# A change to a kernel

A Trainium2 kernel in Tile. Each change is traced through the code before it is run; then its result is given, and at the end why.

## The inputs

From the reference program:

~~~python
D_MODEL = 2048
BATCH = 1
SEQ = 512
DEPTH = 2
CTX_LEN = 256
GRID_W = 64
EPS = 1e-6
NEG = -1e30
N_MOD = 3
A_HEADS = 4
A_DK = 128
A_DV = 128
A_WIDTH = A_HEADS * A_DV
B_HEADS = 4
B_DH = 128
B_WIDTH = B_HEADS * B_DH
C_Q_HEADS = 8
C_KV_HEADS = 2
C_DH = 128
C_WIDTH = C_Q_HEADS * C_DH
MIX_WIDTH = A_WIDTH + B_WIDTH + C_WIDTH
CHUNK = 64
CONV_WIDTH = 3
ATTN_BLOCK = 128
WINDOW = 128
ROPE_BASE = 10000.0
ROPE_AXIS_DIM = C_DH // 2
PROJ_LAYOUT = (
    ('a_q', A_HEADS * A_DK), ('a_f_fwd', A_HEADS * A_DK), ('a_f_bwd', A_HEADS * A_DK),
    ('a_i', A_WIDTH), ('a_gate', A_WIDTH),
    ('b_q', B_WIDTH), ('b_k', B_WIDTH), ('b_v', B_WIDTH), ('b_o', B_WIDTH),
    ('b_gates', 4 * B_HEADS), ('b_z', B_WIDTH),
    ('c_q', C_WIDTH), ('c_k', C_KV_HEADS * C_DH), ('c_v', C_KV_HEADS * C_DH), ('c_z', C_WIDTH),
)
PROJ_WIDTH = 3 * A_HEADS * A_DK + 2 * A_WIDTH + 5 * B_WIDTH + 4 * B_HEADS + 2 * C_WIDTH + 2 * C_KV_HEADS * C_DH
_drawn_inputs = setup_inputs
def setup_inputs(seed: int = 0) -> dict:
    key = jax.random.key(seed)
    ks = jax.random.split(key, 16)
    nrm = jax.random.normal
    x = nrm(ks[0], (BATCH, SEQ, D_MODEL), jnp.float32)
    c = nrm(ks[1], (BATCH, D_MODEL), jnp.float32)
    ctx = nrm(ks[2], (BATCH, CTX_LEN, D_MODEL), jnp.float32)
    c_ctx = nrm(ks[3], (D_MODEL,), jnp.float32)
    w_mod = nrm(ks[4], (DEPTH, D_MODEL, N_MOD * D_MODEL), jnp.float32) * D_MODEL ** -0.5
    b_mod = 0.02 * nrm(ks[5], (DEPTH, N_MOD * D_MODEL), jnp.float32)
    g_pre = 1.0 + 0.05 * nrm(ks[6], (DEPTH, D_MODEL), jnp.float32)
    g_post = 1.0 + 0.05 * nrm(ks[7], (DEPTH, D_MODEL), jnp.float32)
    w_in = nrm(ks[8], (DEPTH, D_MODEL, PROJ_WIDTH), jnp.float32) * D_MODEL ** -0.5
    hgrn_lb_logits = nrm(ks[9], (DEPTH, 2 * A_HEADS * A_DK), jnp.float32)
    mlstm_conv_w = nrm(ks[10], (DEPTH, CONV_WIDTH, 2 * B_WIDTH), jnp.float32) * CONV_WIDTH ** -0.5
    i_bias = 0.1 * nrm(ks[11], (DEPTH, 2, 1, B_HEADS), jnp.float32)
    f_bias = 3.0 + 3.0 * jax.random.uniform(ks[12], (DEPTH, 2, 1, B_HEADS), jnp.float32)
    mlstm_gate_bias = jnp.concatenate([i_bias, f_bias], axis=2).reshape(DEPTH, 4 * B_HEADS)
    attn_sink = nrm(ks[13], (DEPTH, C_Q_HEADS), jnp.float32)
    w_out = nrm(ks[14], (DEPTH, MIX_WIDTH, D_MODEL), jnp.float32) * MIX_WIDTH ** -0.5
    return {'x': x, 'c': c, 'ctx': ctx, 'c_ctx': c_ctx, 'w_mod': w_mod, 'b_mod': b_mod,
            'g_pre': g_pre, 'g_post': g_post, 'w_in': w_in, 'hgrn_lb_logits': hgrn_lb_logits,
            'mlstm_conv_w': mlstm_conv_w, 'mlstm_gate_bias': mlstm_gate_bias,
            'attn_sink': attn_sink, 'w_out': w_out}
def setup_inputs(seed=0):
    import zlib
    import numpy as np
    out = dict(_drawn_inputs(seed))
    spreads = {}
    factors = {'hgrn_lb_logits': 4.815, 'attn_sink': 8.0}
    for name, (base, spread) in spreads.items():
        noise = np.random.default_rng([zlib.crc32(name.encode()), seed]).standard_normal(out[name].shape)
        drawn = base * np.exp(spread * noise) if base else spread * noise
        out[name] = jnp.asarray(drawn.astype(out[name].dtype))
    for name, factor in factors.items():
        out[name] = (out[name] * factor).astype(out[name].dtype)
    return out
~~~

## The kernel

This version passes the check below. Parts that the changes do not touch are left out, as marked.

~~~python
from contextlib import ExitStack
import numpy as np
import concourse.bass as bass
import concourse.tile as tile
from concourse import mybir
F32 = mybir.dt.float32
F32R = mybir.dt.float32r
I32 = mybir.dt.int32
AF = mybir.ActivationFunctionType
ALU = mybir.AluOpType
AX = mybir.AxisListType
P = 128
D = 2048
KT = 16
NL = 512
NC = 256
NT = NL + NC
XW = NL + 2 + NC
CO = NL + 2
DEPTH = 2
# ... lines 21 to 23 left out
COLP = [0, 128, 256, 384, CO, CO + 128]
COLN = [0, 128, 256, 384, 512, 640]
# ... lines 26 to 39 left out
NAMES = tile_names()
TIDX = {n: i for i, n in enumerate(NAMES)}
LAST_CTX = {"bg"} | {f"{p}{h}" for p in ("af", "ab", "ai", "bk", "bv") for h in range(4)} | {
    "ck0", "ck1", "cv0", "cv1"}
def emit(tc, I, out, cfg=None, dbg=None):
    nc = tc.nc
    cfg = cfg or {}
    layers = cfg.get("layers", DEPTH)
    only = cfg.get("only", None)
    ctx = ExitStack()
# ... lines 50 to 56 stand in the diff
    def sps(n, name):
        return psS.tile([P, 512], F32, tag="s", name=name)[:, 0:n]
    def dump(name, ap):
        if dbg is not None and name in dbg:
            nc.sync.dma_start(dbg[name], ap)
    def cload(name, shape):
        t = const.tile(shape, F32, name="c_" + name)
        nc.sync.dma_start(t, I[name])
        return t
    cc = cload("cc", [P, KT, 2])
# ... lines 67 to 69 left out
    sel = cload("sel", [P, 2])
    ident = cload("ident", [P, P])
    lbl = cload("lbl", [P, DEPTH, 8])
    convw = cload("convw", [P, DEPTH, 8, 3])
    gbias = cload("gbias", [P, DEPTH])
# ... lines 75 to 89 stand in the diff
    lb_mx = const.tile([P, 8], F32, name="lb_mx")
    lb_e = const.tile([P, 2, 8], F32, name="lb_e")
    def emit_lb():
        V.tensor_tensor(out=lb_mx, in0=lbl[:, 0], in1=lbl[:, 1], op=ALU.max)
        for j in range(2):
            V.tensor_tensor(out=lb_e[:, j], in0=lbl[:, j], in1=lb_mx, op=ALU.subtract)
        S.activation(out=lb_e, in_=lb_e, func=AF.Exp)
        V.tensor_tensor(out=lb_mx, in0=lb_e[:, 0], in1=lb_e[:, 1], op=ALU.add)
        V.reciprocal(out=lb_mx, in_=lb_mx)
        for j in range(2):
            V.tensor_tensor(out=lb_e[:, j], in0=lb_e[:, j], in1=lb_mx, op=ALU.mult)
        V.tensor_tensor(out=lbt[:, 0], in0=lb_e[:, 0], in1=lb_e[:, 1], op=ALU.add)
        V.tensor_tensor(out=lbt[:, 0], in0=lbt[:, 0], in1=lb_e[:, 0], op=ALU.subtract)
        V.tensor_scalar(out=lbt[:, 1], in0=lbt[:, 0], scalar1=-1.0, scalar2=1.0,
                        op0=ALU.mult, op1=ALU.add)
    def rsqrt_cols(pool, ss, n, mult, tag):
        r = pool.tile([P, 8], F32, tag=tag + "r", name=tag + "r")[:, 0:n]
# ... lines 107 to 121 stand in the diff
        ps = sps(n, "ssps")
        for j, c in enumerate(cols):
            T.matmul(ps[:, j:j + 1], acc[:, c:c + P], one, start=True, stop=True)
# ... lines 125 to 161 stand in the diff
            T.matmul(p2[:, 2 * j:2 * j + 2], mo[:, j * P:j * P + P], sel, start=True, stop=True)
        f0 = 4 * n
        V.tensor_tensor(out=modt[l][:, f0:f0 + 4, :], in0=p2.rearrange("p (a b) -> p a b", b=2),
                        in1=bmod[:, l, f0:f0 + 4].unsqueeze(2).to_broadcast([P, 4, 2]), op=ALU.add)
        k0 = 4 * (n % 4)
        ks = slice(k0, k0 + 4)
        if n < 4:
            S.copy(out=shh[l][:, ks], in_=modt[l][:, ks])
            V.tensor_tensor(out=shl[l][:, ks], in0=modt[l][:, ks], in1=shh[l][:, ks].bitcast(F32),
                            op=ALU.subtract)
        elif n < 8:
            V.scalar_tensor_tensor(out=gs[l][:, ks], in0=modt[l][:, f0:f0 + 4], scalar=1.0,
                                   in1=gpre[:, l, ks].unsqueeze(2).to_broadcast([P, 4, 2]),
                                   op0=ALU.add, op1=ALU.mult)
        else:
            V.tensor_tensor(out=gg[l][:, ks], in0=modt[l][:, f0:f0 + 4],
# ... lines 178 to 253 stand in the diff
            return up.tile([P, 776], F32, tag="z", name=name, bufs=2)
        def E_(name):
            return up.tile([P, 776], F32, tag="e", name=name, bufs=2)
        def small(tag, n, bufs=2):
            return up.tile([P, n], F32, tag=tag, name=tag, bufs=bufs)
# ... lines 259 to 269 stand in the diff
            for j, (c0, n) in enumerate(((0, NL), (CO, NC))):
                if j == 1 and is_lat(nm):
                    continue
                b = dst[:, NL + j:NL + j + 1]
                if extra is None:
                    V.tensor_scalar(out=dst[:, c0:c0 + n], in0=dst[:, c0:c0 + n], scalar1=b,
                                    scalar2=None, op0=ALU.add)
                else:
                    V.tensor_scalar(out=dst[:, c0:c0 + n], in0=dst[:, c0:c0 + n], scalar1=b,
                                    scalar2=extra, op0=ALU.add, op1=ALU.add)
            return dst
        def width(nm):
            return NL if is_lat(nm) else XW
        def silu_inplace(z, w, mul=None):
            e = E_("sg")
            S.activation(out=e[:, 0:w], in_=z[:, 0:w], func=AF.Sigmoid)
            if mul is None:
                V.tensor_tensor(out=z[:, 0:w], in0=z[:, 0:w], in1=e[:, 0:w], op=ALU.mult)
            else:
                V.scalar_tensor_tensor(out=z[:, 0:w], in0=z[:, 0:w], scalar=mul, in1=e[:, 0:w],
                                       op0=ALU.mult, op1=ALU.mult)
        def to_tokens(src, dst, chunks, width_=P):
# ... lines 292 to 300 left out
        OUTC = [0, 1, 2, 3] if last else ALLC
        nout = len(OUTC)
# ... lines 303 to 312 left out
        def token_norm(tok):
# ... lines 314 to 318 left out
            rs = rsqrt_cols(up, ss[:, 0:nout], nout, 1.0 / 128.0, "tn")
            t3 = tok[:, 0:nout * P].rearrange("p (c w) -> p c w", w=P)
            V.tensor_tensor(out=t3, in0=t3, in1=rs.unsqueeze(2).to_broadcast([P, nout, P]), op=ALU.mult)
        gT = up.tile([P, 2, 6, 4, 4], F32, name="gT")
# ... lines 323 to 335 stand in the diff
                for s0, d0, n in ((CO, 0, NC), (0, NC, NL)):
                    def rd(t, a):
                        x = t[a:a + 32, s0:s0 + n]
# ... lines 339 to 350 left out
            mp, dd, cr = small("gmp", 6, 1), small("gdd", 6, 1), small("gcr", 6, 1)
            V.memset(mp[:, 0:1], 0.0)
            V.tensor_copy(mp[:, 1:6], c3(M_)[:, 0:5, 127])
# ... lines 354 to 367 stand in the diff
                        x = t[r0:r0 + 32, s0:s0 + n]
                        return x[:, ::-1] if rev else x
                    V.tensor_copy(NB[r0:r0 + 32, d0:d0 + n], rd(B_))
                    for q, (src, fn, sc) in enumerate(((A_, AF.Copy, 1.0), (WI, AF.Exp, 1.0),
                                                       (WS, AF.Exp, 1.0), (M_, AF.Exp, -1.0))):
                        S.activation(out=PK[d][32 * q:32 * q + 32, d0:d0 + n], in_=rd(src), func=fn,
                                     scale=sc)
# ... lines 375 to 377 left out
            for d in range(2):
                for g in ((0, 1, 2, 3), (4, 5)):
                    n = len(g)
                    ps = sps(n * P, "gtps")
                    for j, c in enumerate(g):
                        T.transpose(ps[:, j * P:j * P + P], PK[d][:, c * P:c * P + P], ident)
                    V.tensor_copy(gT[:, d, g[0]:g[0] + n],
# ... lines 385 to 412 stand in the diff
                        for i in range(2):
                            for c in range(2):
                                o = i * 512 + slot * 64
                                t0 = i * P + 64 * c
                                T.matmul(lv[64 * c:64 * c + 64, o:o + 64],
# ... lines 418 to 429 stand in the diff
                        V.tensor_copy(v4(km, 0)[:, :, 0], v4(kf)[:, :, 0])
                        V.tensor_copy(v4(km, 0)[:, :, 1], v4(kb)[:, :, 1])
# ... lines 432 to 448 left out
                    for f_ in (ff, fb):
                        V.tensor_tensor(out=tot(f_, 0), in0=tot(f_, 0), in1=tot(f_, 1), op=ALU.mult)
# ... lines 451 to 457 stand in the diff
                            r = slice(64 * a, 64 * a + 64)
                            V.tensor_reduce(out=AT[r, c * P + 64 * a:c * P + 64 * a + 64],
# ... lines 460 to 464 left out
                for j, src in enumerate((kf, kb)):
                    for i in range(2):
                        o = (2 * j + i) * P
                        T.transpose(ps[:, o:o + P], src[:, c0 + i * P:c0 + i * P + P], ident)
                cn = chunks[0] * P
# ... lines 470 to 481 stand in the diff
                if prev is None:
                    V.tensor_copy(dst, ps)
# ... lines 484 to 508 left out
        def conv(z, dst, nm, i):
            segs = ((0, NL),) if is_lat(nm) else ((0, NL), (CO, NC))
# ... lines 511 to 520 left out
        def unit_b(h):
# ... lines 522 to 527 left out
            for nm, dst, i, mul in ((f"bq{h}", q, h, SCALE), (f"bk{h}", k, 4 + h, None)):
                z = evac(nm, proj(nm), Z("zb"))
                conv(z, dst, nm, i)
# ... lines 531 to 537 stand in the diff
                T.matmul(ps, k[:, COLP[c]:COLP[c] + P], q[:, COLP[c]:COLP[c] + P], start=True, stop=True)
                for d in range(2):
                    e = small("dexp", P, 3)
                    S.activation(out=e, in_=bb[d][:, cs], func=AF.Exp, bias=gT[:, d, c, 0, h:h + 1])
                    sg = 1 if d == 0 else -1
# ... lines 543 to 545 left out
            vt = U(2, "bvt")
            zv = evac(f"bv{h}", proj(f"bv{h}"), Z("zv"))
# ... lines 548 to 554 stand in the diff
                for d, order in enumerate((FWD, BWD)):
                    c = order[j]
                    cs = slice(c * P, c * P + P)
                    if c in OUTC:
# ... lines 559 to 562 left out
                        else:
                            p2 = sps(129, "nps2")
# ... lines 565 to 567 left out
                    if j < 5:
# ... lines 569 to 573 left out
                        cn = small(f"C{d}", 129)
# ... lines 575 to 582 left out
            for d in range(2):
                r = rd[:, 6 * d:6 * d + nout]
                den = n3[d][:, 0:nout, 128]
# ... lines 586 to 592 stand in the diff
                                op0=ALU.mult)
                V.scalar_tensor_tensor(out=hs[:, cs], in0=n3[1][:, c, 0:P], scalar=rd[:, 6 + c:7 + c],
# ... lines 595 to 598 left out
            for g in (OUTC[0:4], OUTC[4:6]):
# ... lines 600 to 603 left out
                for j, c in enumerate(g):
                    T.transpose(ps[:, j * P:j * P + P], o[:, COLP[c]:COLP[c] + P], ident)
                cs = slice(g[0] * P, g[0] * P + n)
# ... lines 607 to 616 stand in the diff
            V.tensor_tensor(out=z[:, 0:NL], in0=z[:, 0:NL], in1=cosT, op=ALU.mult)
            V.tensor_tensor(out=z[:, 0:NL], in0=z[:, 0:NL], in1=t[:, 0:NL], op=ALU.add)
        def attend(h, c, qc, kr, vt, loc, dst):
# ... lines 620 to 652 left out
            for j, c in enumerate(blocks):
                T.matmul(ps, vt[:, c * P:c * P + P], pt[:, j * P:j * P + P], start=(j == 0),
                         stop=(j == len(blocks) - 1))
# ... lines 656 to 664 stand in the diff
                t = U(2 + g, f"cvt{g}")
# ... lines 666 to 712 stand in the diff
            if mods:
                emit_mod(*mods.pop(0))
        for h in range(4):
            unit_b(h)
            if mods:
                emit_mod(*mods.pop(0))
# ... lines 719 to 790 stand in the diff
    inv = (np.float32(10000.0) ** (-np.arange(0, 64, 2, dtype=np.float32) / np.float32(64))).astype(np.float32)
    row = (t // 64).astype(np.float32)[:, None] * inv[None]
# ... lines 793 to 811 left out
def win_columns():
# ... lines 813 to 819 left out
    cols = []
    for nm in NAMES:
# ... lines 822 to 831 left out
def host_arrays(x, c, ctx, c_ctx, w_mod, b_mod, g_pre, g_post, w_in, hgrn_lb_logits, mlstm_conv_w,
                mlstm_gate_bias, attn_sink, w_out):
    f = lambda a: np.ascontiguousarray(np.asarray(a))
    a = {}
    xt, ct = np.asarray(x)[0].T, np.asarray(ctx)[0].T
# ... lines 837 to 857 stand in the diff
    a["convw"] = f(cw.transpose(3, 0, 2, 1))
    gb = np.asarray(mlstm_gate_bias)
# ... lines 860 to 864 left out
    sel = np.zeros((P, 2), np.float32)
# ... lines 866 to 873 left out
def kernel(**inputs):
# ... lines 875 to 878 left out
    I = {k: nc.dram_tensor(f"in_{k}", v.shape, mybir.dt.from_np(v.dtype), kind="ExternalInput").ap()
# ... lines 880 to 886 left out
~~~

## The check

Each version is built for the chip and then run in the instruction-level simulator with its race detector on. The run must end, and the outputs must be finite and agree with the reference within bounds. A version can fail by a data race, a semaphore race, a deadlock, NaN or inf, wrong values, a read of memory that it has not written, or a refusal by the build. The simulator fills memory that was never written with NaN and refuses most reads of bytes that still belong to an earlier tile. Tile gives a tile its slot at its first write; tiles of one tag take their slots in the order in which the code first writes them, while other ready work may be reordered; a deadlock over slots is found when the kernel is built. The race detector takes semaphore waits and drains, with what follows from them, as order. Queue order serves between TensorE's matmuls and transposes, except in the row-tile case below; on another engine it does not order a compute instruction's write after an earlier compute instruction's read, whatever the distance. It also counts as data races, when nothing orders them, two engines on one PSUM bank and 32-partition quadrant, reads included; two matmuls from different row tiles of one tiling mode into one bank and quadrant; and two Pool instructions in which different Q7 cores both read or both write the same 16 partitions, the cores being counted from each operand's start partition. A wait on an engine's compute instruction covers its earlier compute instructions. Most reads of SBUF or PSUM bytes last written under another tensor's name are refused, padding included.

## Change 1, to the kernel above

~~~diff
--- before.py
+++ after.py
@@ -50,7 +50,7 @@
     V, S, G, T = nc.vector, nc.scalar, nc.gpsimd, nc.tensor
     const = ctx.enter_context(tc.tile_pool(name="const", bufs=1))
     xp = ctx.enter_context(tc.tile_pool(name="xp", bufs=1))
-    wp = ctx.enter_context(tc.tile_pool(name="wp", bufs=2))
+    wp = ctx.enter_context(tc.tile_pool(name="wp", bufs=4))
     psP = ctx.enter_context(tc.tile_pool(name="psP", bufs=2, space=bass.MemoryType.PSUM))
     psW = ctx.enter_context(tc.tile_pool(name="psW", bufs=1, space=bass.MemoryType.PSUM))
     psS = ctx.enter_context(tc.tile_pool(name="psS", bufs=2, space=bass.MemoryType.PSUM))
@@ -75,15 +75,14 @@
     sink = cload("sink", [P, DEPTH, 8])
     amask = cload("amask", [P, 7, 64])
     cmask = cload("cmask", [P, 2, P])
-    cosT = cload("cosT", [P, NL])
-    sinT = cload("sinT", [P, NL])
     one = const.tile([P, 1], F32, name="one")
     V.memset(one, 1.0)
     rb = const.tile([P, XW], F32, name="rb")
     nsink = const.tile([P, DEPTH, 8], F32, name="nsink")
     V.tensor_scalar(out=nsink, in0=sink, scalar1=-1.0, scalar2=None, op0=ALU.mult)
-    x1d = tc.dram_tile([KT, P, NL], F32, name="x1d")
-    mixd = [tc.dram_tile([KT, P, NT], F32, name=f"mixd{l}") for l in range(DEPTH)]
+    nc.scalar.preload_act_table_set("sigmoid_and_others")
+    x1d = [tc.dram_tile([P, NL], F32, name=f"x1d{k}") for k in range(KT)]
+    mixd = [[tc.dram_tile([P, NT], F32, name=f"mixd{l}_{k}") for k in range(KT)] for l in range(DEPTH)]
     bbd = [tc.dram_tile([8, NT], F32, name=f"bbd{l}") for l in range(DEPTH)]
     crd = [tc.dram_tile([8, 6], F32, name=f"crd{l}") for l in range(DEPTH)]
     lbt = const.tile([P, 2, 8], F32, name="lbt")
@@ -107,15 +106,16 @@
         y = pool.tile([P, 8], F32, tag=tag + "y", name=tag + "y")[:, 0:n]
         t = pool.tile([P, 8], F32, tag=tag + "t", name=tag + "t")[:, 0:n]
         V.tensor_scalar(out=r, in0=ss, scalar1=mult, scalar2=EPS, op0=ALU.mult, op1=ALU.add)
+        h = pool.tile([P, 8], F32, tag=tag + "h", name=tag + "h")[:, 0:n]
+        V.tensor_scalar(out=h, in0=r, scalar1=-0.5, scalar2=None, op0=ALU.mult)
         V.tensor_scalar(out=y.bitcast(I32), in0=r.bitcast(I32), scalar1=1, scalar2=None,
                         op0=ALU.arith_shift_right)
         V.tensor_scalar(out=y.bitcast(I32), in0=y.bitcast(I32), scalar1=-1, scalar2=0x5F3759DF,
                         op0=ALU.mult, op1=ALU.add)
         for _ in range(3):
             V.tensor_tensor(out=t, in0=y, in1=y, op=ALU.mult)
-            V.tensor_tensor(out=t, in0=t, in1=r, op=ALU.mult)
-            V.tensor_scalar(out=t, in0=t, scalar1=-0.5, scalar2=1.5, op0=ALU.mult, op1=ALU.add)
-            V.tensor_tensor(out=y, in0=y, in1=t, op=ALU.mult)
+            V.tensor_tensor(out=t, in0=t, in1=h, op=ALU.mult)
+            V.scalar_tensor_tensor(out=y, in0=t, scalar=1.5, in1=y, op0=ALU.add, op1=ALU.mult)
         return y
     def token_rstd(pool, acc, cols, dst, dcols, tag):
         n = len(cols)
@@ -125,37 +125,32 @@
         ss = pool.tile([P, 8], F32, tag=tag + "s", name=tag + "s")
         V.tensor_copy(ss[:, 0:n], ps)
         y = rsqrt_cols(pool, ss[:, 0:n], n, 1.0 / D, tag)
-        w = psW.tile([P, 1024], F32, tag="w", name="rbps")
-        for j in range(n):
-            T.matmul(w[:, j * P:j * P + P], y[:, j:j + 1].to_broadcast([P, P]), ident,
-                     start=True, stop=True)
-        V.tensor_copy(dst[:, 0:NL], w[:, 0:NL])
-        if n > 4:
-            V.tensor_copy(dst[:, dcols:dcols + NC], w[:, NL:NL + NC])
-    scs = const.tile([P, KT, 32], F32, name="scs")
+        for d0, js in ((0, range(0, min(n, 4))), (dcols, range(4, n))):
+            if len(js):
+                w = sps(len(js) * P, "rbps")
+                for i, j in enumerate(js):
+                    T.matmul(w[:, i * P:i * P + P], y[:, j:j + 1].to_broadcast([P, P]), ident,
+                             start=True, stop=True)
+                V.tensor_copy(dst[:, d0:d0 + len(js) * P], w)
+    def stage(src, n=512, pri=False):
+        t = wp.tile([P, 512], F32, tag="st", name="st", bufs=5)
+        nc.sync.dma_start(t[:, 0:n], src)
+        return t
     modt = [const.tile([P, 48, 2], F32, name=f"modt{l}") for l in range(DEPTH)]
     gs = [const.tile([P, KT, 2], F32, name=f"gs{l}") for l in range(DEPTH)]
     gg = [const.tile([P, KT, 2], F32, name=f"gg{l}") for l in range(DEPTH)]
     shh = [const.tile([P, KT, 2], F32R, name=f"shh{l}") for l in range(DEPTH)]
     shl = [const.tile([P, KT, 2], F32R, name=f"shl{l}") for l in range(DEPTH)]
-    def emit_silu_c():
-        V.memset(scs, 0.0)
-        sg = const.tile([P, KT, 2], F32, name="sgc")
-        S.activation(out=sg, in_=cc, func=AF.Sigmoid)
-        V.tensor_tensor(out=scs[:, :, 0:2], in0=sg, in1=cc, op=ALU.mult)
+    sc2 = const.tile([P, KT, 2], F32, name="sc2")
+    scs = const.tile([P, 512], F32, name="scs")
     def emit_mod(l, n):
         ps = sps(512, "modps")
-        for q in range(4):
-            ws = []
-            for r in range(2):
-                raw = wp.tile([P, 2, 512], F32, tag="raw", name="wm", bufs=3)
-                nc.sync.dma_start(raw, I["wmod"][l, n, 2 * q + r])
-                ws.append(raw)
-            for j in range(4):
-                kt = 4 * q + j
-                T.matmul(ps[32 * j:32 * j + 32, :], scs[:, kt, :], ws[j // 2][:, j % 2, :],
-                         start=(q == 0), stop=(q == 3), tile_position=(0, 32 * j))
-        mo = wp.tile([P, 512], F32, tag="raw", name="mo", bufs=3)
+        for kt in range(KT):
+            w = stage(I["wmod"][l, n, kt])
+            j = kt % 4
+            T.matmul(ps[32 * j:32 * j + 32, :], scs[:, 32 * kt:32 * kt + 32], w,
+                     start=(kt < 4), stop=(kt >= KT - 4), tile_position=(0, 32 * j))
+        mo = wp.tile([P, 512], F32, tag="st", name="mo", bufs=5)
         S.copy(out=mo, in_=ps)
         p2 = sps(8, "modp2")
         for j in range(4):
@@ -178,76 +173,121 @@
                             in1=gpost[:, l, ks].unsqueeze(2).to_broadcast([P, 4, 2]), op=ALU.mult)
     xh = [None] * KT
     xl = [None] * KT
-    def load_half(src):
+    def load_w(src, split=True):
         with tc.high_priority():
-            raw = wp.tile([P, 8, P], F32, tag="raw", name="raw", bufs=3)
+            raw = wp.tile([P, 4, P], F32, tag="raw", name="raw", bufs=6)
             nc.sync.dma_start(raw, src)
-            hi = wp.tile([P, 8, P], F32R, tag="hi", name="hi")
-            lo = wp.tile([P, 8, P], F32R, tag="lo", name="lo")
+            if not split:
+                return raw
+            hi = wp.tile([P, 4, P], F32R, tag="hi", name="hi")
+            lo = wp.tile([P, 4, P], F32R, tag="lo", name="lo")
             S.copy(out=hi, in_=raw)
             V.tensor_tensor(out=lo, in0=raw, in1=hi.bitcast(F32), op=ALU.subtract)
         return hi, lo
     class Proj:
-        def __init__(self, src, segs):
+        def __init__(self, src, segs, wide=False):
             self.src, self.segs = src, segs
-            self.ps = psP.tile([P, 1024], F32, tag="p", name="pp")
-            self.w = {}
-        def load(self, hf):
-            self.w[hf] = load_half(self.src[hf])
+            if wide:
+                self.ps = psW.tile([P, 1024], F32, tag="w", name="pp")
+            else:
+                self.ps = psP.tile([P, 1024], F32, tag="p", name="pp")
+        def load(self, q):
+            self.w = load_w(self.src[q])
         def mm(self, kt):
-            hi, lo = self.w[kt // 8]
-            k = kt % 8
+            hi, lo = self.w
+            k = kt % 4
             prods = ((hi, xh), (hi, xl), (lo, xh))
             for i, (w, x) in enumerate(prods):
                 for x0, n, p0 in self.segs:
                     T.matmul(self.ps[:, p0:p0 + n], w[:, k, :], x[kt][:, x0:x0 + n],
                              start=(kt == 0 and i == 0), stop=(kt == KT - 1 and i == 2))
-    def run_proj(projs):
-        for hf in range(2):
+    def run_proj(projs, before=None):
+        for q in range(4):
+            if before is not None:
+                before(q)
             for p in projs:
-                p.load(hf)
-            for kt in range(8 * hf, 8 * hf + 8):
+                p.load(q)
+            for kt in range(4 * q, 4 * q + 4):
                 for p in projs:
                     p.mm(kt)
     SEG_ALL = ((0, NL, 0), (NL, XW - NL, NL))
+    SEG_EARLY = ((0, NL, 0), (CO, NC, CO))
     SEG_LAT = ((0, 256, 256), (256, 258, 512))
     SEG_OUT = ((0, NL, 0), (CO, NC, NL))
     SEG_OUTL = ((0, NL, 0),)
-    def split_x(l, kt, src, n_ctx):
+    def new_x(kt):
         xh[kt] = xp.tile([P, XW], F32R, tag=f"xh{kt}", name=f"xh{kt}")
         xl[kt] = xp.tile([P, XW], F32R, tag=f"xl{kt}", name=f"xl{kt}")
-        for j, (d0, s0, n) in enumerate(((0, 0, NL), (CO, NL, NC))):
-            S.activation(out=xh[kt][:, d0:d0 + n], in_=src[:, s0:s0 + n], func=AF.Copy,
-                         scale=gs[l][:, kt, j:j + 1])
-            V.scalar_tensor_tensor(out=xl[kt][:, d0:d0 + n], in0=src[:, s0:s0 + n],
-                                   scalar=gs[l][:, kt, j:j + 1],
-                                   in1=xh[kt][:, d0:d0 + n].bitcast(F32),
+    def split_part(kt, d0, n, src, scale=None):
+        h, lo = xh[kt][:, d0:d0 + n], xl[kt][:, d0:d0 + n]
+        if scale is None:
+            S.copy(out=h, in_=src)
+            V.tensor_tensor(out=lo, in0=src, in1=h.bitcast(F32), op=ALU.subtract)
+        else:
+            S.activation(out=h, in_=src, func=AF.Copy, scale=scale)
+            V.scalar_tensor_tensor(out=lo, in0=src, scalar=scale, in1=h.bitcast(F32),
                                    op0=ALU.mult, op1=ALU.subtract)
+    def put_shift(l, kt):
         V.tensor_copy(xh[kt][:, NL:CO], shh[l][:, kt, :].bitcast(F32))
         V.tensor_copy(xl[kt][:, NL:CO], shl[l][:, kt, :].bitcast(F32))
-    emit_silu_c()
-    V.memset(rb[:, NL:CO], 1.0)
-    with tc.tile_pool(name="pre", bufs=1) as pre:
-        xs = []
-        acc = pre.tile([P, NT], F32, name="acc")
-        for kt in range(KT):
-            x = pre.tile([P, NT], F32, name=f"xs{kt}")
-            nc.sync.dma_start(x, I["xin"][kt])
-            xs.append(x)
-            if kt == 0:
-                S.activation(out=acc, in_=x, func=AF.Square)
+    EARLY = ["bg", "aq0", "af0", "ab0", "ai0", "ag0"]
+    def emit_start(U, early_dst):
+        V.memset(rb[:, NL:CO], 1.0)
+        shs = U(11, "shs")
+        V.memset(scs[:, 0:512], 0.0)
+        V.memset(shs[:, 0:512], 0.0)
+        sg = const.tile([P, KT, 2], F32, name="sgc")
+        S.activation(out=sg, in_=cc, func=AF.Sigmoid)
+        V.tensor_tensor(out=sc2, in0=sg, in1=cc, op=ALU.mult)
+        V.tensor_copy(scs[:, 0:512].rearrange("p (k w) -> p k w", w=32)[:, :, 0:2], sc2)
+        acc = U(9, "acc")
+        emit_mod(0, 4)
+        def part(q):
+            if q < 3:
+                emit_mod(0, 5 + q)
+            for kt in range(4 * q, 4 * q + 4):
+                new_x(kt)
+                sq = U(7 + kt % 2, "sq")
+                for j, (s0, d0, n) in enumerate(((0, 0, NL), (NL, CO, NC))):
+                    x = stage(I["xin"][kt][:, s0:s0 + n], n)
+                    dst = acc if kt == 0 else sq
+                    S.activation(out=dst[:, s0:s0 + n], in_=x[:, 0:n], func=AF.Square)
+                    split_part(kt, d0, n, x[:, 0:n], gs[0][:, kt, j:j + 1])
+                if kt:
+                    V.tensor_tensor(out=acc[:, 0:NT], in0=acc[:, 0:NT], in1=sq[:, 0:NT], op=ALU.add)
+        ps = [Proj(I["win"][0, TIDX[nm]], SEG_EARLY, wide=(i == 2)) for i, nm in enumerate(EARLY[:3])]
+        run_proj(ps, part)
+        token_rstd(const, acc, COLN, rb, CO, "rs")
+        for i, nm in enumerate(EARLY):
+            if i < 3:
+                p = ps[i]
             else:
-                sq = pre.tile([P, NT], F32, tag="sq", name="sq", bufs=2)
-                S.activation(out=sq, in_=x, func=AF.Square)
-                V.tensor_tensor(out=acc, in0=acc, in1=sq, op=ALU.add)
-        for n in (4, 5, 6, 7, 0, 1, 2, 3):
+                p = Proj(I["win"][0, TIDX[nm]], SEG_EARLY)
+                run_proj([p])
+            for c0, n in ((0, NL), (CO, NC)):
+                V.tensor_tensor(out=early_dst[nm][:, c0:c0 + n], in0=p.ps[:, c0:c0 + n],
+                                in1=rb[:, c0:c0 + n], op=ALU.mult)
+        for n in range(4):
             emit_mod(0, n)
-        token_rstd(pre, acc, COLN, rb, CO, "rs0")
-        for kt in range(KT):
-            split_x(0, kt, xs[kt], True)
-    emit_lb()
+            for kt in range(4 * n, 4 * n + 4):
+                put_shift(0, kt)
+        V.tensor_copy(shs[:, 0:512].rearrange("p (k w) -> p k w", w=32)[:, :, 0:2], modt[0][:, 0:KT, :])
+        for nm in EARLY:
+            ps = sps(P, "shps")
+            for q in range(4):
+                raw = load_w(I["win"][0, TIDX[nm], q], split=False)
+                for j in range(4):
+                    kt = 4 * q + j
+                    T.matmul(ps[32 * j:32 * j + 32, :], shs[:, 32 * kt:32 * kt + 32], raw[:, j, :],
+                             start=(q == 0), stop=(q == 3), tile_position=(0, 32 * j))
+            so = wp.tile([P, 512], F32, tag="st", name="so", bufs=5)
+            S.copy(out=so[:, 0:P], in_=ps)
+            p2 = sps(2, "shp2")
+            T.matmul(p2, so[:, 0:P], sel, start=True, stop=True)
+            V.tensor_copy(early_dst[nm][:, NL:CO], p2)
     def run_units(l, last, up, mods):
         mods = list(mods)
+        early = {}
         def U(i, name):
             return up.tile([P, 776], F32, tag=f"u{i}", name=name)
         def Z(name):
@@ -259,11 +299,17 @@
         def is_lat(nm):
             return last and nm not in LAST_CTX
         def proj(nm):
+            if nm in early:
+                return None
+            if nm in ready:
+                return ready.pop(nm)
             p = Proj(I["win"][l, TIDX[nm]], SEG_LAT if is_lat(nm) else SEG_ALL)
             run_proj([p])
             return p
         def evac(nm, p, dst, extra=None):
-            if is_lat(nm):
+            if nm in early:
+                dst = early[nm]
+            elif is_lat(nm):
                 V.tensor_tensor(out=dst[:, 0:CO], in0=p.ps[:, 256:256 + CO], in1=rb[:, 0:CO], op=ALU.mult)
             else:
                 V.tensor_tensor(out=dst[:, 0:XW], in0=p.ps[:, 0:XW], in1=rb, op=ALU.mult)
@@ -323,13 +369,13 @@
         crb = up.tile([P, 48], F32, name="crb")
         def b_gates():
             p = proj("bg")
-            z = evac("bg", p, Z("zg"), extra=gbias[:, l:l + 1])
+            z = evac("bg", p, None if early else Z("zg"), extra=gbias[:, l:l + 1])
             L = E_("Lg")
             S.activation(out=L[:, 0:XW], in_=z[:, 0:XW], func=AF.Abs)
             S.activation(out=L[:, 0:XW], in_=L[:, 0:XW], func=AF.Exp, scale=-1.0)
             S.activation(out=L[:, 0:XW], in_=L[:, 0:XW], func=AF.Ln, bias=one)
-            Ji, Jf = U(13, "Ji"), U(12, "Jf")
-            F_, M_ = U(11, "Fg"), U(10, "Mg")
+            Ji, Jf = U(6, "Ji"), U(7, "Jf")
+            F_, M_ = U(8, "Fg"), U(9, "Mg")
             G.memset(Ji[:, 0:NT], 0.0)
             G.memset(Jf[:, 0:NT], 0.0)
             for r0, rev in ((0, False), (64, True)):
@@ -354,14 +400,14 @@
             V.tensor_tensor(out=dd, in0=c3(F_)[:, :, 127], in1=c3(M_)[:, :, 127], op=ALU.subtract)
             V.tensor_tensor(out=cr, in0=dd, in1=mp, op=ALU.add)
             S.activation(out=cr, in_=cr, func=AF.Exp)
-            A_, B_ = U(9, "Ag"), U(8, "Bg")
-            WI, WS = U(7, "WI"), U(6, "WS")
+            A_, B_ = U(10, "Ag"), Z("Bg")
+            WI, WS = E_("WI"), E_("WS")
             V.tensor_tensor(out=A_[:, 0:NT], in0=Ji[:, 0:NT], in1=F_[:, 0:NT], op=ALU.subtract)
             V.tensor_tensor(out=B_[:, 0:NT], in0=F_[:, 0:NT], in1=M_[:, 0:NT], op=ALU.subtract)
             V.tensor_tensor(out=c3(WI), in0=c3(B_), in1=mp.unsqueeze(2).to_broadcast([P, 6, P]), op=ALU.add)
             V.tensor_tensor(out=c3(WS), in0=c3(A_), in1=dd.unsqueeze(2).to_broadcast([P, 6, P]), op=ALU.add)
-            NB = U(13, "NB")
-            PK = [U(5, "PF"), U(12, "PB")]
+            NB = U(6, "NB")
+            PK = [U(7, "PF"), U(8, "PB")]
             for d, (r0, rev) in enumerate(((0, False), (64, True))):
                 for s0, d0, n in ((0, NL, NC), (NC, 0, NL)):
                     def rd(t):
@@ -385,28 +431,29 @@
                                   ps.rearrange("p (c q r) -> p c q r", q=4, r=32)[:, :, :, 0:4])
         def unit_a(h):
             qn, fn_, bn, vn, gn = f"aq{h}", f"af{h}", f"ab{h}", f"ai{h}", f"ag{h}"
-            q = evac(qn, proj(qn), U(0, "aq"))
+            E0 = h == 0 and bool(early)
+            q = evac(qn, proj(qn), None if E0 else U(0, "aq"))
             silu_inplace(q, width(qn))
-            ff, fb, kf, kb = U(1, "aff"), U(2, "afb"), U(3, "akf"), U(4, "akb")
+            ff, fb = (early[fn_], early[bn]) if E0 else (U(1, "aff"), U(2, "afb"))
+            kf, kb = U(3, "akf"), U(4, "akb")
             for d, (nm, f_, k_) in enumerate(((fn_, ff, kf), (bn, fb, kb))):
-                z = evac(nm, proj(nm), Z("zf"))
-                S.activation(out=f_[:, 0:XW], in_=z[:, 0:XW], func=AF.Sigmoid)
-                S.activation(out=k_[:, 0:XW], in_=z[:, 0:XW], func=AF.Sigmoid, scale=-1.0)
+                evac(nm, proj(nm), f_)
+                S.activation(out=k_[:, 0:XW], in_=f_[:, 0:XW], func=AF.Sigmoid, scale=-1.0)
+                S.activation(out=f_[:, 0:XW], in_=f_[:, 0:XW], func=AF.Sigmoid)
                 if l > 0:
                     i = 4 * d + h
                     V.tensor_scalar(out=f_[:, 0:XW], in0=f_[:, 0:XW], scalar1=lbt[:, 1, i:i + 1],
                                     scalar2=lbt[:, 0, i:i + 1], op0=ALU.mult, op1=ALU.add)
                     V.tensor_scalar(out=k_[:, 0:XW], in0=k_[:, 0:XW], scalar1=lbt[:, 1, i:i + 1],
                                     scalar2=None, op0=ALU.mult)
-            AT, Qf, Qb = U(6, "AT"), U(7, "Qf"), U(8, "Qb")
-            Ktf, Ktb = U(9, "Ktf"), U(10, "Ktb")
+            Qf, Qb = U(6, "Qf"), q
+            AT = U(7, "AT")
+            Ktf, Ktb = U(8, "Ktf"), U(9, "Ktb")
             for gi, (c0, chunks) in enumerate(((CO, (4, 5)), (0, (0, 1)), (256, (2, 3)))):
                 sc = chunks[0] in OUTC
                 g = slice(c0, c0 + 256)
                 if sc:
-                    V.tensor_tensor(out=Qf[:, g], in0=q[:, g], in1=ff[:, g], op=ALU.mult)
-                    V.tensor_tensor(out=Qb[:, g], in0=q[:, g], in1=fb[:, g], op=ALU.mult)
-                    ks = small("qk", 512, 3)[:, 0:256]
+                    ks = small("qk", 512)[:, 0:256]
                     V.tensor_tensor(out=ks, in0=kf[:, g], in1=kb[:, g], op=ALU.add)
                     lv = psW.tile([P, 1024], F32, tag="w", name="lv")
                     def score(slot, kk, qq, k0, q0):
@@ -418,12 +465,14 @@
                                          kk[:, k0 + t0:k0 + t0 + 64], qq[:, q0 + t0:q0 + t0 + 64],
                                          start=True, stop=True, tile_position=(0, 64 * c))
                     score(6, ks, q, 0, c0)
+                    V.tensor_tensor(out=Qf[:, g], in0=q[:, g], in1=ff[:, g], op=ALU.mult)
+                    V.tensor_tensor(out=Qb[:, g], in0=q[:, g], in1=fb[:, g], op=ALU.mult)
                 b = 1
                 while b <= 64:
                     def v4(t, o=c0):
                         return t[:, o:o + 256].rearrange("p (n two b) -> p n two b", two=2, b=b)
                     if sc and b < 64:
-                        qk = small("qk", 512, 3)
+                        qk = small("qk", 512)
                         qm, km = qk[:, 0:256], qk[:, 256:512]
                         V.tensor_copy(v4(qm, 0)[:, :, 1], v4(Qf)[:, :, 1])
                         V.tensor_copy(v4(qm, 0)[:, :, 0], v4(Qb)[:, :, 0])
@@ -451,7 +500,7 @@
                     b *= 2
                 if sc:
                     for i, c in enumerate(chunks):
-                        tm = small("qk", 512, 3)[:, 0:448]
+                        tm = small("qk", 512)[:, 0:448]
                         V.tensor_tensor(out=tm, in0=lv[:, i * 512:i * 512 + 448],
                                         in1=amask.rearrange("p l t -> p (l t)"), op=ALU.mult)
                         for a in range(2):
@@ -470,12 +519,12 @@
                 S.copy(out=Ktf[:, cn:cn + 256], in_=ps[:, 0:256])
                 S.copy(out=Ktb[:, cn:cn + 256], in_=ps[:, 256:512])
             vt = U(5, "avt")
-            zv = evac(vn, proj(vn), Z("zv"))
+            zv = evac(vn, proj(vn), None if E0 else Z("zv"))
             to_tokens(zv, vt, ALLC)
-            gt = evac(gn, proj(gn), U(11, "ag"))
+            gt = evac(gn, proj(gn), None if E0 else U(10, "ag"))
             silu_inplace(gt, width(gn))
-            Sf = U(13, "Sf")
-            yt = U(12, "yt")
+            Sf = U(11, "Sf")
+            yt = E_("yt")
             def upd(Kt, f_, c, prev, dst):
                 ps = sps(P, "sps")
                 T.matmul(ps, Kt[:, c * P:c * P + P], vt[:, c * P:c * P + P], start=True, stop=True)
@@ -531,7 +580,7 @@
                 silu_inplace(dst, width(nm), mul)
             kt = U(3, "bkt")
             to_tokens(k, kt, ALLC)
-            WT = [U(9, "WTf"), U(10, "WTb")]
+            WT = [U(8, "WTf"), U(9, "WTb")]
             for c in OUTC:
                 ps = sps(P, "stps")
                 cs = slice(c * P, c * P + P)
@@ -548,7 +597,7 @@
             vt3 = vt[:, 0:6 * 129].rearrange("p (c w) -> p c w", w=129)
             V.memset(vt3[:, :, 128:129], 1.0)
             to_tokens(zv, vt, ALLC, 129)
-            num = [U(11, "numf"), U(12, "numb")]
+            num = [U(10, "numf"), U(11, "numb")]
             n3 = [t[:, 0:6 * 129].rearrange("p (c w) -> p c w", w=129) for t in num]
             st = [None, None]
             for j in range(6):
@@ -586,7 +635,7 @@
                 V.scalar_tensor_tensor(out=r, in0=den, scalar=-1.0, in1=den, op0=ALU.mult, op1=ALU.max)
                 V.tensor_tensor(out=r, in0=r, in1=gT[:, d, 0:nout, 3, h], op=ALU.max)
                 V.reciprocal(out=r, in_=r)
-            hs = U(13, "hs")
+            hs = U(8, "hs")
             for c in OUTC:
                 cs = slice(c * P, c * P + P)
                 V.tensor_scalar(out=hs[:, cs], in0=n3[0][:, c, 0:P], scalar1=rd[:, c:c + 1], scalar2=None,
@@ -607,10 +656,10 @@
                 V.tensor_tensor(out=hs[:, cs], in0=ps, in1=hs[:, cs], op=ALU.mult)
             token_norm(hs)
             zn = f"bz{h}"
-            gt = evac(zn, proj(zn), U(8, "bz"))
+            gt = evac(zn, proj(zn), U(7, "bz"))
             silu_inplace(gt, width(zn))
             to_mixed(hs, gt, 4 + h)
-        def rope(z):
+        def rope(z, cosT, sinT):
             t = E_("rope")
             V.tensor_tensor(out=t[0:64, 0:NL], in0=z[64:P, 0:NL], in1=sinT[64:P], op=ALU.mult)
             V.tensor_tensor(out=t[64:P, 0:NL], in0=z[0:64, 0:NL], in1=sinT[0:64], op=ALU.mult)
@@ -656,9 +705,14 @@
             dst(ps)
         def unit_c():
             kr, vt = [], []
+            cs_ = U(6, "cosT")
+            sn_ = U(7, "sinT")
+            nc.sync.dma_start(cs_[:, 0:NL], I["cosT"])
+            nc.sync.dma_start(sn_[:, 0:NL], I["sinT"])
+            cosT, sinT = cs_[:, 0:NL], sn_[:, 0:NL]
             for g in range(2):
                 z = evac(f"ck{g}", proj(f"ck{g}"), U(g, f"ckr{g}"))
-                rope(z)
+                rope(z, cosT, sinT)
                 kr.append(z)
             for g in range(2):
                 z = evac(f"cv{g}", proj(f"cv{g}"), Z("zcv"))
@@ -666,47 +720,53 @@
                 to_tokens(z, t, ALLC)
                 vt.append(t)
             ys = {}
+            def put_mix(kt, m):
+                nc.sync.dma_start(mixd[l][kt][:, 0:NL], m[:, 0:NL])
+                if not last:
+                    nc.sync.dma_start(mixd[l][kt][:, NL:NT], m[:, CO:XW])
             def queries(h, gate):
                 nm = f"cq{h}"
                 g = h // 4
                 q = evac(nm, proj(nm), U(4 + h % 2, "cq"))
-                rope(q)
+                rope(q, cosT, sinT)
                 if gate:
-                    gt = evac(f"cz{h}", proj(f"cz{h}"), U(10 + h % 4, "cz"))
-                    silu_inplace(gt, width(f"cz{h}"))
-                    m = U(6 + h % 2, "cm")
+                    m = evac(f"cz{h}", proj(f"cz{h}"), U(10 + h % 2, "cz"))
+                    silu_inplace(m, width(f"cz{h}"))
                 else:
-                    m = ys[h] = U(10 + h % 4, "cy")
+                    m = ys[h] = U((10, 11, 0, 2)[h % 4], "cy")
                 for c in OUTC:
                     loc = []
                     if c < 4:
                         loc = [(b, {-1: 0, 0: None, 1: 1}[b - c]) for b in (c - 1, c, c + 1) if 0 <= b < 4]
                     def dst(ps, c=c):
-                        cn = slice(c * P, c * P + P)
+                        cn = slice(COLP[c], COLP[c] + P)
                         if gate:
-                            V.tensor_tensor(out=m[:, cn], in0=ps, in1=gt[:, COLP[c]:COLP[c] + P], op=ALU.mult)
+                            V.tensor_tensor(out=m[:, cn], in0=ps, in1=m[:, cn], op=ALU.mult)
                         else:
                             S.copy(out=m[:, cn], in_=ps)
                     attend(h, c, q[:, COLP[c]:COLP[c] + P], kr[g], vt[g], loc, dst)
                 if gate:
-                    nc.sync.dma_start(mixd[l][8 + h][:, 0:nout * P], m[:, 0:nout * P])
+                    put_mix(8 + h, m)
             for h in range(4):
                 queries(h, True)
-                if mods:
-                    emit_mod(*mods.pop(0))
             for h in range(4, 8):
                 queries(h, False)
-                if mods:
-                    emit_mod(*mods.pop(0))
             for h in range(4, 8):
                 nm = f"cz{h}"
-                gt = evac(nm, proj(nm), U(6 + h % 4, "cz"))
+                gt = evac(nm, proj(nm), U(4 + h % 2, "cz"))
                 silu_inplace(gt, width(nm))
                 y = ys[h]
-                V.tensor_tensor(out=y[:, 0:NL], in0=y[:, 0:NL], in1=gt[:, 0:NL], op=ALU.mult)
-                if not last:
-                    V.tensor_tensor(out=y[:, NL:NT], in0=y[:, NL:NT], in1=gt[:, CO:XW], op=ALU.mult)
-                nc.sync.dma_start(mixd[l][8 + h][:, 0:nout * P], y[:, 0:nout * P])
+                w = NL if last else XW
+                for c0, n in ((0, NL), (CO, NC)):
+                    if c0 < w:
+                        V.tensor_tensor(out=y[:, c0:c0 + n], in0=y[:, c0:c0 + n], in1=gt[:, c0:c0 + n],
+                                        op=ALU.mult)
+                put_mix(8 + h, y)
+        if l == 0:
+            early.update({"bg": Z("zg"), "aq0": U(0, "aq"), "af0": U(1, "aff"), "ab0": U(2, "afb"),
+                          "ai0": Z("zv"), "ag0": U(10, "ag")})
+            emit_start(U, early)
+            emit_lb()
         b_gates()
         for h in range(4):
             unit_a(h)
@@ -719,72 +779,76 @@
         unit_c()
         for m_ in mods:
             emit_mod(*m_)
+    ready = {}
     for l in range(layers):
         last = l == DEPTH - 1
         mods = ([(0, n) for n in (8, 9, 10, 11)] + [(1, n) for n in range(12)]) if l == 0 else []
         with tc.tile_pool(name=f"unit{l}", bufs=1, reuse_waits="tile") as up:
             run_units(l, last, up, mods)
         with tc.tile_pool(name=f"post{l}", bufs=1, reuse_waits="tile") as pp:
+            segs = SEG_OUTL if last else SEG_OUT
+            parts = ((0, 0, NL),) if last else ((0, 0, NL), (CO, NL, NC))
             W_ = NL if last else NT
             for kt in range(KT):
-                m = pp.tile([P, NT], F32, tag="stage", name="mst", bufs=2)[:, 0:W_]
-                nc.sync.dma_start(m, mixd[l][kt][:, 0:W_])
-                xh[kt] = xp.tile([P, XW], F32R, tag=f"xh{kt}", name=f"xh{kt}")
-                xl[kt] = xp.tile([P, XW], F32R, tag=f"xl{kt}", name=f"xl{kt}")
-                for d0, s0, n in ((0, 0, NL), (CO, NL, NC)):
-                    if s0 < W_:
-                        S.copy(out=xh[kt][:, d0:d0 + n], in_=m[:, s0:s0 + n])
-                        V.tensor_tensor(out=xl[kt][:, d0:d0 + n], in0=m[:, s0:s0 + n],
-                                        in1=xh[kt][:, d0:d0 + n].bitcast(F32), op=ALU.subtract)
-            segs = SEG_OUTL if last else SEG_OUT
+                new_x(kt)
+                for d0, s0, n in parts:
+                    split_part(kt, d0, n, stage(mixd[l][kt][:, s0:s0 + n], n)[:, 0:n])
             ys = [None] * KT
             acc = pp.tile([P, NT], F32, name="acc")[:, 0:W_]
             rby = pp.tile([P, NT], F32, name="rby")
-            groups = [[0, 1]] + [[j] for j in range(2, KT)]
-            for g in groups:
+            def square_sum(src, first):
+                if first:
+                    S.activation(out=acc, in_=src, func=AF.Square)
+                else:
+                    sq = pp.tile([P, NT], F32, tag="sq", name="sq", bufs=2)[:, 0:W_]
+                    S.activation(out=sq, in_=src, func=AF.Square)
+                    V.tensor_tensor(out=acc, in0=acc, in1=sq, op=ALU.add)
+            for g in [[0, 1]] + [[j] for j in range(2, KT)]:
                 pr = [Proj(I["wout"][l, j], segs) for j in g]
                 run_proj(pr)
                 for j, p in zip(g, pr):
                     ys[j] = pp.tile([P, NT], F32, name=f"y{j}")[:, 0:W_]
-                    S.copy(out=ys[j], in_=p.ps[:, 0:W_])
-                    if j == 0:
-                        S.activation(out=acc, in_=ys[j], func=AF.Square)
-                    else:
-                        sq = pp.tile([P, NT], F32, tag="sq", name="sq", bufs=1)[:, 0:W_]
-                        S.activation(out=sq, in_=ys[j], func=AF.Square)
-                        V.tensor_tensor(out=acc, in0=acc, in1=sq, op=ALU.add)
-            token_rstd(pp, acc, COLN[0:W_ // P], rby, NL, "rsy")
-            dump(f"mix{l}", mixd[l])
+                    square_sum(p.ps[:, 0:W_], j == 0)
+                    for v, (d0, s0, n) in enumerate(parts):
+                        S.activation(out=ys[j][:, s0:s0 + n], in_=p.ps[:, s0:s0 + n], func=AF.Copy,
+                                     scale=gg[l][:, j, v:v + 1])
+            token_rstd(const, acc, COLN[0:W_ // P], rby, NL, "rs")
+            if dbg is not None and f"mix{l}" in dbg:
+                for kt in range(KT):
+                    nc.sync.dma_start(dbg[f"mix{l}"][kt], mixd[l][kt][:, 0:W_])
             cont = l + 1 < layers
-            if cont:
-                acc2 = pp.tile([P, NT], F32, name="acc2")
-            for kt in range(KT):
-                xr = pp.tile([P, NT], F32, tag="stage", name="xr", bufs=2)[:, 0:W_]
-                if l == 0:
-                    nc.sync.dma_start(xr, I["xin"][kt])
-                else:
-                    nc.sync.dma_start(xr, x1d[kt])
-                for j, (s0, n) in enumerate(((0, NL), (NL, NC))):
-                    if s0 < W_:
-                        V.scalar_tensor_tensor(out=ys[kt][:, s0:s0 + n], in0=ys[kt][:, s0:s0 + n],
-                                               scalar=gg[l][:, kt, j:j + 1], in1=rby[:, s0:s0 + n],
-                                               op0=ALU.mult, op1=ALU.mult)
-                V.tensor_tensor(out=ys[kt], in0=ys[kt], in1=xr, op=ALU.add)
-                if not cont:
-                    nc.sync.dma_start(out[kt], ys[kt][:, 0:NL])
-                    if layers == 1 and dbg is not None and "hctx" in dbg:
-                        nc.sync.dma_start(dbg["hctx"][kt], ys[kt][:, NL:NT])
-                else:
-                    nc.sync.dma_start(x1d[kt], ys[kt][:, 0:NL])
-                    split_x(l + 1, kt, ys[kt], True)
-                    if kt == 0:
-                        S.activation(out=acc2, in_=ys[kt], func=AF.Square)
-                    else:
-                        sq = pp.tile([P, NT], F32, tag="sq", name="sq", bufs=1)
-                        S.activation(out=sq, in_=ys[kt], func=AF.Square)
-                        G.tensor_tensor(out=acc2, in0=acc2, in1=sq, op=ALU.add)
-            if cont:
-                token_rstd(pp, acc2, COLN, rb, CO, "rs1")
+            def post(kt):
+                if cont:
+                    new_x(kt)
+                y = ys[kt]
+                V.tensor_tensor(out=y, in0=y, in1=rby[:, 0:W_], op=ALU.mult)
+                for v, (d0, s0, n) in enumerate(parts):
+                    xr = stage(I["xin"][kt][:, s0:s0 + n] if l == 0 else x1d[kt], n)
+                    eng = G if v == 0 else V
+                    eng.tensor_tensor(out=y[:, s0:s0 + n], in0=y[:, s0:s0 + n], in1=xr[:, 0:n], op=ALU.add)
+                    if cont:
+                        split_part(kt, d0, n, y[:, s0:s0 + n], gs[l + 1][:, kt, v:v + 1])
+                        if v == 0:
+                            nc.sync.dma_start(x1d[kt], y[:, 0:NL])
+                    elif v == 0:
+                        nc.sync.dma_start(out[kt], y[:, 0:NL])
+                    elif dbg is not None and "hctx" in dbg:
+                        nc.sync.dma_start(dbg["hctx"][kt], y[:, NL:NT])
+                if cont:
+                    put_shift(l + 1, kt)
+                    square_sum(y, kt == 0)
+            if not cont:
+                for kt in range(KT):
+                    post(kt)
+            else:
+                def before(q):
+                    for kt in range(4 * q, 4 * q + 4):
+                        post(kt)
+                lead = [(nm, Proj(I["win"][l + 1, TIDX[nm]], SEG_LAT if nm not in LAST_CTX else SEG_ALL, wide=(i == 2)))
+                        for i, nm in enumerate(("bg", "af0", "ab0"))]
+                run_proj([p for _, p in lead], before)
+                token_rstd(const, acc, COLN, rb, CO, "rs")
+                ready.update(lead)
     ctx.close()
 def rope_tables():
     t = np.arange(NL)
@@ -837,21 +901,21 @@
     a["xin"] = f(np.concatenate([xt, ct], axis=1).reshape(KT, P, NT))
     cc = np.stack([np.asarray(c)[0], np.asarray(c_ctx)], axis=1)
     a["cc"] = f(cc.reshape(KT, P, 2).transpose(1, 0, 2))
-    wm = np.asarray(w_mod).reshape(DEPTH, 8, 2, P, 12, 512)
-    a["wmod"] = f(wm.transpose(0, 4, 1, 3, 2, 5))
+    wm = np.asarray(w_mod).reshape(DEPTH, KT, P, 12, 512)
+    a["wmod"] = f(wm.transpose(0, 3, 1, 2, 4))
     a["bmod"] = f(np.asarray(b_mod).reshape(DEPTH, 48, P).transpose(2, 0, 1))
     a["gpre"] = f(np.asarray(g_pre).reshape(DEPTH, KT, P).transpose(2, 0, 1))
     a["gpost"] = f(np.asarray(g_post).reshape(DEPTH, KT, P).transpose(2, 0, 1))
     cols = win_columns()
     nt = len(NAMES)
     wi = np.asarray(w_in)
-    w = np.zeros((DEPTH, nt, 2, P, 8, P), wi.dtype)
-    wr = wi.reshape(DEPTH, 2, 8, P, wi.shape[2])
+    w = np.zeros((DEPTH, nt, KT, P, P), wi.dtype)
+    wr = wi.reshape(DEPTH, KT, P, wi.shape[2])
     for i in range(nt):
         ok = cols[i] >= 0
-        w[:, i][..., ok] = wr[..., cols[i][ok]].transpose(0, 1, 3, 2, 4)
-    a["win"] = w
-    wo = np.asarray(w_out).reshape(DEPTH, 2, 8, P, KT, P)
+        w[:, i][..., ok] = wr[..., cols[i][ok]]
+    a["win"] = np.ascontiguousarray(w.reshape(DEPTH, nt, 4, 4, P, P).transpose(0, 1, 2, 4, 3, 5))
+    wo = np.asarray(w_out).reshape(DEPTH, 4, 4, P, KT, P)
     a["wout"] = f(wo.transpose(0, 4, 1, 3, 2, 5))
     a["lbl"] = f(np.asarray(hgrn_lb_logits).reshape(DEPTH, 8, P).transpose(2, 0, 1))
     cw = np.asarray(mlstm_conv_w).reshape(DEPTH, 3, 8, P)
~~~

### Trace

1. The hunks, in order.
   - Pools: `wp` goes to bufs=4.
   - Constants: `cosT`/`sinT` leave const, an activation table preload is added, and `x1d` and `mixd` become lists of DRAM tiles.
   - `rsqrt_cols` gets `h` (-0.5·r). `token_rstd` broadcasts through `sps` instead of psW.
   - `stage` adds tag "st" (5 slots of 2 KiB). `emit_mod` reads one kt per stage.
   - `load_w` works in quarters: raw 6 × 2 KiB, hi and lo 4 × 2 KiB each. `Proj` may take psW.
   - `emit_start` moves layer 0's input phase into the unit pool, with tiles on u0, u1, u2, u7 to u11 and z.
   - `proj`/`evac` consult `early` and `ready`.
   - `b_gates`: Ji u6, Jf u7, Fg u8, Mg u9, Ag u10, Bg on z, WI/WS on e, NB u6, PK on u7/u8.
   - `unit_a`, `unit_b` and `unit_c` are renumbered; yt goes on e. RoPE tables are loaded into u6/u7.
   - The post phase is fused with the next layer's first three projections. Host arrays are re-laid out.

2. Host layouts. `win` is built as (DEPTH, nt, 16, P, P), then (…,4,4,P,P) transposed to [q, partition, k, column]; `src[q]` is [128,4,128], matching `raw`. For `wout`, axes (D,4,4,P,KT,P) transposed by (0,4,1,3,2,5) give [D, out tile, q, P, k, P]. For `wmod`, [l, n, kt] is [128,512], which is the stage shape. All three close.

3. `rsqrt_cols`. t = y², then t·(-0.5r), then y = (t+1.5)·y. This is the same Newton step as before.

4. PSUM. psP has 2 tiles of 2 banks, psW one of 2 banks, psS 2 tiles of one bank: 8 banks. Three projections in `emit_start` use psP twice and psW once. `SEG_EARLY` writes columns 0..511 and 514..769, so each matmul output lies in one bank, as the Trainium skill's PSUM page requires, and each bank holds one group. The in-between `emit_mod` and `token_rstd` use only `sps`.

5. Order of the modulation values. `emit_mod(0, 4)` precedes part(0), which reads gs for kt 0..3. part(0) emits mod 5, which writes gs 4..7 for part(1). part(2) emits mod 7 for part(3), kt 12..15. Shifts come later: mods 0..3, then `put_shift`. The early tiles get columns NL:CO from `shp2`, and `evac` then adds them as bias. Every such column has a writer before its read.

6. Slots of the early tiles. What does each hold, and until when? With l == 0:
   `early.update({"bg": Z("zg"), "aq0": U(0, "aq"), "af0": U(1, "aff"), "ab0": U(2, "afb"), "ai0": Z("zv"), "ag0": U(10, "ag")})`.
   `U` has tag `u{i}` in a pool opened with bufs=1 and gives no bufs of its own, so one slot each. `emit_start` writes all six with `V.tensor_tensor(out=early_dst[nm][:, c0:c0 + n], ...)`. From there ag0 owns u10.

7. When is u10 released? In `unit_a(0)`, `gt = evac(gn, proj(gn), None if E0 else U(10, "ag"))` returns early["ag0"], updates it, and `silu_inplace(gt, width(gn))` reads it. So ag0 remains live at least to that silu. The code calls `b_gates()` before `unit_a`.

8. Does `b_gates` need u10? Yes: `A_, B_ = U(10, "Ag"), Z("Bg")`, and its first write is `V.tensor_tensor(out=A_[:, 0:NT], in0=Ji[:, 0:NT], in1=F_[:, 0:NT], op=ALU.subtract)`. That write must wait until ag0's accessors in `unit_a(0)` are done. Program order alone does not make this fatal, since ready work may run ahead. The question is whether `unit_a(0)` can finish with ag0 while A_ is still waiting.

9. Could the silu of gt run early? Its input is the early tile plus its bias columns, so that much can. It needs an e slot for "sg", though. Tag e has two slots, and in code order Lg, WI and WS come before unit_a's sg tiles. WI is first written from B_ and can proceed, but WS is written by `V.tensor_tensor(out=c3(WS), in0=c3(A_), ...)`, which needs A_. First writes of one tag keep code order, so even q's first sg waits behind WS, and WS waits behind A_. The gate's silu therefore cannot complete before A_ is written, and A_ cannot be written before that silu releases ag0. This is a cycle.

10. Is there a second, independent path? The gate's purpose is to multiply yt, but the lines of that multiply are left out. Without it, `Qf, Qb = U(6, "Qf"), q` still queues behind NB on u6, which queues behind Ji, which A_'s write reads; so Qf is stuck too. Ktf on u8 and Ktb on u9 likewise sit behind F_ and M_, and F_ is read by A_'s write. The cycle of step 9 rests only on printed lines: ag0 → silu(gt) → sg on e → WS → A_ → u10 → ag0.

11. Might another release break it? With Z, zg is followed by zv and then Bg; Bg waits only for zg, whose readers lie in `b_gates` before A_, so z does not help or hurt. ag0 has no other holder: `early["ag0"]` is the sole tile, and no copy moves it elsewhere. A_ has no alternative slot. Layer 1 has an empty `early`, so there ag is first written after A_; the clash belongs to layer 0, which always runs.

12. Remaining places. In `emit_start`, acc on u9 and sq on u7/u8 end before Mg, Jf and Fg; shs on u11 ends before Sf. `ready` in layer 1 holds bg and af0 in psP and ab0 in psW; aq0 then takes bg's slot, and lv follows ab0's evacuation, so those chains advance. In `post`, `new_x(kt)` follows every wout projection; rby and acc have tracked reuse. `G.tensor_tensor` touches only SBUF, legal for GpSimd. What `preload_act_table_set` does the Trainium skill does not say.

13. Weighing. Layouts, arithmetic, PSUM and new operands hold on the printed lines. The u10 clash is met on every schedule: Ag needs the slot that ag0 gives up only after work queued behind Ag. The forecast is a slot deadlock, expected to be found while the kernel is built, before any value is computed.

Verdict before the run: it deadlocks (chance of passing: 4 in 100).

### Result

The version deadlocked.

~~~text
DeadlockException: Deadlock detected!
Tile Ag_1916 (needed by I-1920, InstTensorTensor from kernel.py::405) is waiting for a slot of tag 'u10' of pool 'unit0' (bufs=1); all of that tag's slots are held by ag_182.
Tile PB_1926 (needed by I-1943, InstActivation from kernel.py::419) is waiting for a slot of tag 'u8' of pool 'unit0' (bufs=1); all of that tag's slots are held by Fg_1889.
Tile NB_1924 (needed by I-1927, InstTensorCopy from kernel.py::416) is waiting for a slot of tag 'u6' of pool 'unit0' (bufs=1); all of that tag's slots are held by Ji_1887.
Tile st_2516 (needed by I-2517, InstDMACopy from kernel.py::137) is waiting for a slot of tag 'st' (without tag= or offset=, a tile's tag is its name) of pool 'wp' (bufs=5); all of that tag's slots are held by st_2501, st_2504, st_2507, st_2510, st_2513.
Tile aq_2679 (needed by I-2680, InstTensorTensor from kernel.py::315) is waiting for a slot of tag 'u0' of pool 'unit0' (bufs=1); all of that tag's slots are held by aq_178.
Tile pp_2816 (needed by I-2823, InstMatmult from kernel.py::202) is waiting for a slot of tag 'p' of pool 'psP' (bufs=2); all of that tag's slots are held by pp_2558, pp_2690.
Tile aff_2686 (needed by I-2811, InstTensorTensor from kernel.py::315) is waiting for a slot of tag 'u1' of pool 'unit0' (bufs=1); all of that tag's slots are held by aff_179.
Tile hi_3334 (needed by I-3336, InstTensorCopy from kernel.py::184) is waiting for a slot of tag 'hi' (without tag= or offset=, a tile's tag is its name) of pool 'wp' (bufs=4); all of that tag's slots are held by hi_2819, hi_2849, hi_2879, hi_2909.
Tile raw_3527 (needed by I-3528, InstDMACopy from kernel.py::179) is waiting for a slot of tag 'raw' (without tag= or offset=, a tile's tag is its name) of pool 'wp' (bufs=6); all of that tag's slots are held by raw_3332, raw_3362, raw_3392, raw_3422, raw_3467, raw_3497.
If the tiles on a line above must be live at the same time, raise bufs= for their tag or give some of them another tag.
[cut]
~~~

## Trying a fix

Step 9 found it: the first line has Ag_1916 waiting at kernel.py::405 for u10 (bufs=1), held by ag_182. PB_1926 and NB_1924 follow; the message is cut. Ag needs a slot free throughout `b_gates`: u11 qualifies, between shs and Sf, without another tag.

~~~diff
--- before.py
+++ after.py
@@ -401,5 +401,5 @@
             V.tensor_tensor(out=cr, in0=dd, in1=mp, op=ALU.add)
             S.activation(out=cr, in_=cr, func=AF.Exp)
-            A_, B_ = U(10, "Ag"), Z("Bg")
+            A_, B_ = U(11, "Ag"), Z("Bg")
             WI, WS = E_("WI"), E_("WS")
             V.tensor_tensor(out=A_[:, 0:NT], in0=Ji[:, 0:NT], in1=F_[:, 0:NT], op=ALU.subtract)
~~~

Ag now waits only for the shift matmuls that read shs, all written before `b_gates`; its own readers finish before Sf needs u11. WS, PK and the later silu then advance. No tag or byte is added. The remaining risk is a second clash that the cut message hides, most likely in the renumbered `unit_b`, where left-out lines also take slots, or a fault seen only when the simulator runs. Chance of passing: 77 in 100.

The patched version passed the check.

The pass confirms that u11 can hold `Ag` and that no second clash lay behind this one; the patched version was not run on a chip. The patch cures the fault for the check and keeps the whole change. It gives up one freedom: `Ag` waits for the readers of `shs`, and `Sf` for those of `Ag`. The worry over `unit_b` was a guess at left-out lines.

## Why change 1 failed

The rule is the check's own: a tile gets its slot at its first write, and tiles of one tag are first written in code order, so on a single-slot tag the holder's last reader must be able to run without the waiter. In the kernel before the change, `Ag` was on u9, and `ag`, on u11, was first written in `unit_a`, after `b_gates`, so neither waited for the other's later work.

On a chip. The build stops while the instructions are being ordered, so no program exists and nothing reaches a chip.

The trace in hindsight. Steps 6 to 9 decided it: they give the holder of u10, the waiter, and the reason the gate's silu cannot run first. Step 13's forecast that the build would find it is borne out. Step 10 is borne out in part: the queues on u6 and u8 are printed, while Qf and Ktf behind them do not appear in the uncut text. Step 11's statement on the readers of zg rests partly on left-out lines. The pass of the patched version agrees with step 12, whose slots for the other renumbered tiles were left as they stood.

To carry over. When a change computes tiles earlier and keeps them live across a helper, list every tag they hold and count the slots of each one that the helper writes too. Where all of them are held, ask whether a holder's last use can run before the helper's write; it cannot where it needs what follows from that write, through data or through a tag queued behind it.
